# A change to a kernel

A Trainium2 kernel in Tile. Each change is traced through the code before it is run; then its result is given, and at the end why.

## The inputs

From the reference program:

~~~python
D_MODEL = 2048
BATCH = 1
SEQ = 256
DEPTH = 1
ATTN_HEADS = 8
HEAD_DIM = 128
ATTN_WIDTH = ATTN_HEADS * HEAD_DIM
CONV_WIDTH = D_MODEL // 2
CONV_K = 3
MOBA_BLOCK = 256
MOBA_TOP_K = 3
QUERY_CHUNK = 64
D_FF = 4 * D_MODEL
PLE_DIM = 256
RMS_EPS = 1e-6
IN_SIZES = (ATTN_WIDTH, ATTN_WIDTH, ATTN_WIDTH, CONV_WIDTH, CONV_WIDTH, CONV_WIDTH, D_MODEL, D_MODEL)
IN_COLS = sum(IN_SIZES)
kernel_name = 'hybrid_moba_shortconv_block'
_drawn_inputs = setup_inputs
def setup_inputs(seed: int = 0) -> dict:
    key = jax.random.key(seed)
    ks = jax.random.split(key, 16)
    f32 = jnp.float32
    def nrm(k, shape, scale):
        return jax.random.normal(k, shape, f32) * scale
    def gain(k, shape):
        return 1.0 + 0.05 * jax.random.normal(k, shape, f32)
    return {
        'x': nrm(ks[0], (BATCH, SEQ, D_MODEL), 1.0),
        'p': nrm(ks[1], (DEPTH, BATCH, SEQ, PLE_DIM), 1.0),
        'g_mix': gain(ks[2], (DEPTH, D_MODEL)),
        'w_in': nrm(ks[3], (DEPTH, D_MODEL, IN_COLS), D_MODEL ** -0.5),
        'g_q': gain(ks[4], (DEPTH, HEAD_DIM)),
        'g_k': gain(ks[5], (DEPTH, HEAD_DIM)),
        'w_conv': nrm(ks[6], (DEPTH, CONV_K, CONV_WIDTH), CONV_K ** -0.5),
        'w_attn_out': nrm(ks[7], (DEPTH, ATTN_WIDTH, D_MODEL), ATTN_WIDTH ** -0.5),
        'w_conv_out': nrm(ks[8], (DEPTH, CONV_WIDTH, D_MODEL), CONV_WIDTH ** -0.5),
        'w_o': nrm(ks[9], (DEPTH, D_MODEL, D_MODEL), D_MODEL ** -0.5),
        'g_mlp': gain(ks[10], (DEPTH, D_MODEL)),
        'w_up': nrm(ks[11], (DEPTH, D_MODEL, D_FF), D_MODEL ** -0.5),
        'w_down': nrm(ks[12], (DEPTH, D_FF, D_MODEL), D_FF ** -0.5),
        'g_ple': gain(ks[13], (DEPTH, D_MODEL)),
        'w_ple_gate': nrm(ks[14], (DEPTH, D_MODEL, D_MODEL), D_MODEL ** -0.5),
        'w_ple_proj': nrm(ks[15], (DEPTH, PLE_DIM, D_MODEL), PLE_DIM ** -0.5),
    }
def setup_inputs(seed=0):
    import zlib
    import numpy as np
    out = dict(_drawn_inputs(seed))
    spreads = {}
    factors = {'g_q': 8.0, 'g_k': 8.0, 'g_ple': 23.076}
    for name, (base, spread) in spreads.items():
        noise = np.random.default_rng([zlib.crc32(name.encode()), seed]).standard_normal(out[name].shape)
        drawn = base * np.exp(spread * noise) if base else spread * noise
        out[name] = __import__('jax').numpy.asarray(drawn.astype(out[name].dtype))
    for name, factor in factors.items():
        out[name] = (out[name] * factor).astype(out[name].dtype)
    return out
~~~

## The kernel

This version passes the check below. Parts that the changes do not touch are left out, as marked.

~~~python
from contextlib import ExitStack
import concourse.bass as bass
import concourse.tile as tile
from concourse import mybir
from concourse.masks import make_causal_mask, make_identity
from concourse._compat import with_exitstack
F32 = mybir.dt.float32
F32R = mybir.dt.float32r
BF16 = mybir.dt.bfloat16
AF = mybir.ActivationFunctionType
ALU = mybir.AluOpType
AX = mybir.AxisListType
PSUM = bass.MemoryType.PSUM
N_SLOT = 44
N_PART = 17
P = 128
S = 256
D = 2048
NT = S // P
HEADS = 8
HD = 128
CW = 512
KU = 4
UNIT = 2048
HALF = UNIT // 2
EPS = 1e-6
SCALE = HD ** -0.5
MASKED = -3.0e38
G_MIX, G_MLP, G_PLE, G_Q, G_K, W_CONV = 0, 16, 32, 48, 49, 50
N_VEC = W_CONV + 24
@with_exitstack
def hybrid_block_kernel(ctx: ExitStack, tc: tile.TileContext, ins: dict, out: bass.AP):
    nc = tc.nc
    const = ctx.enter_context(tc.tile_pool(name="const", bufs=1))
    wp = ctx.enter_context(tc.tile_pool(name="wp", bufs=N_PART))
    bp = ctx.enter_context(tc.tile_pool(name="bp", bufs=N_SLOT))
    sm = ctx.enter_context(tc.tile_pool(name="sm", bufs=2))
    pp = ctx.enter_context(tc.tile_pool(name="pp", bufs=1, space=PSUM))
    dram = ctx.enter_context(tc.tile_pool(name="dram", bufs=1, space=bass.MemoryType.DRAM))
    def slot(shape, dtype, name):
        return bp.tile(shape, dtype, tag="slot", name=name)
    banks = {"acc": [0, 1, 2, 3, 4, 5], "tr": [6, 7]}
    def psum(kind, shape, name):
        i = banks[kind].pop(0)
        banks[kind].append(i)
        return pp.tile(shape, F32, tag=f"b{i}", name=name)
    def bank(name):
        return psum("acc", [P, CW], name)
    ordered = [False]
    last_split = {}
    def behind(ins):
        prev = last_split[ins.ins.engine]
        order = mybir.DependencyInfo(mybir.DependencyClass.NoSync, mybir.DependencyReason.DATA)
        tc.add_manual_dep(ins.ins, prev, order, reason="behind")
    def inorder(ins):
        return tc.keep_in_program_order(ins) if ordered[0] else ins
    def act(*args, **kw):
        return inorder(nc.scalar.activation(*args, **kw))
    def mm(*args, **kw):
        return inorder(nc.tensor.matmul(*args, **kw))
    ordered_loads = [True]
    def load(*args):
        dma = nc.sync.dma_start(*args)
        return tc.keep_in_program_order(dma) if ordered[0] or ordered_loads[0] else dma
    class vec_ops:
        def __getattr__(self, name):
            return lambda *args, **kw: inorder(getattr(nc.vector, name)(*args, **kw))
    dve = vec_ops()
    vec = const.tile([P, N_VEC], F32, name="vec")
    nc.scalar.dma_start(vec, ins["vec"])
    zero = const.tile([P, CW], BF16, name="zero")
    dve.memset(zero, 0.0)
    idle = psum("tr", [P, CW], "idle")
    for _ in range(9):
        mm(idle, zero[:, :P], zero, start=True, stop=True)
    half = const.tile([P, 8], F32, name="half")
    dve.memset(half, -0.5)
    warm = const.tile([P, 8], F32, name="warm")
    act(warm, half, AF.Copy)
    ident = const.tile([P, P], F32, name="ident")
    make_identity(nc, ident)
    ones = const.tile([P, P], F32, name="ones")
# ... lines 83 to 87 left out
    def col(i):
        return vec[:, i:i + 1]
    def rsqrt_mean(dst, sumsq, n, k):
        dve.tensor_scalar(dst, sumsq, 1.0 / n, EPS, op0=ALU.mult, op1=ALU.add)
        nc.gpsimd.tensor_tensor(dst, dst, half[:, :k], op=ALU.pow)
    def high(hi, src):
        act(hi, src, AF.Copy)
    def low(lo, src, hi):
        dve.tensor_sub(lo, src, hi.bitcast(F32))
    def split(hi, lo, src, gain=None):
        if gain is None:
            pair = act(hi, src, AF.Copy), dve.tensor_sub(lo, src, hi.bitcast(F32))
            last_split.update((i.ins.engine, i.ins.name) for i in pair)
        else:
            act(hi, src, AF.Copy, scale=gain)
            dve.scalar_tensor_tensor(lo, src, gain, hi.bitcast(F32), op0=ALU.mult, op1=ALU.subtract)
    def xsplit(xs, k, src, gain=None, room=None):
        x = slot([P, 2, S], F32R, "x") if room is None else room
        split(x[:, 0, :], x[:, 1, :], src, gain)
        xs[k] = x
    def room(name):
        return wp.tile([P, HALF], F32R, tag="room", name=name)
    pending = []
    def run_pending(n):
        for _ in range(min(n, len(pending))):
            pending.pop(0)()
    def split_half(raw, step=HALF, between=None):
        hi = room("w_hi")
        lo = room("w_lo")
        for i in range(0, HALF, step):
            if between:
                between(i // step)
            split(hi[:, i:i + step], lo[:, i:i + step], raw[:, i:i + step])
        return hi, lo
    def load_unit(w):
        raw = wp.tile([P, UNIT], F32, tag="raw", name="raw", bufs=4)
        load(raw, w)
        return [split_half(raw[:, h * HALF:(h + 1) * HALF]) for h in range(2)]
    def load_half(w):
        raw = wp.tile([P, HALF], F32, tag="raw", name="raw", bufs=4)
        load(raw, w)
        return split_half(raw)
    def load_rows(w):
        raw = wp.tile([P, UNIT], F32, tag="raw", name="raw", bufs=4)
        load(raw.rearrange("p (n f) -> p n f", n=4), w.rearrange("n p f -> p n f"))
        src = raw.rearrange("p (n k m) -> p k n m", n=4, k=KU)
        halves = []
        for h in range(2):
            hi = room("w_hi")
            lo = room("w_lo")
            view = [t.rearrange("p (k n m) -> p k n m", n=4, k=2) for t in (hi, lo)]
            for j in range(2):
                split(view[0][:, j], view[1][:, j], src[:, 2 * h + j])
            halves.append((hi, lo))
        return halves
    def rows(units, xs, name, pops=1):
        nu = len(units)
        ps = [bank(f"ps_{name}_{t}") for t in range(NT)]
        for u, unit in enumerate(units):
            wt = unit()
            for j in range(KU):
                k = KU * u + j
                hi, lo = (p[:, (j % 2) * CW:(j % 2 + 1) * CW] for p in wt[j // 2])
                for t in range(NT):
                    xh, xl = (xs[k][:, i, t * P:(t + 1) * P] for i in range(2))
                    mm(ps[t], xh, hi, start=k == 0, stop=False)
                    mm(ps[t], xh, lo, start=False, stop=False)
                    mm(ps[t], xl, hi, start=False, stop=k == KU * nu - 1)
            run_pending(pops)
        return ps
    def qkv(c, loader=load_unit):
        return [lambda u=u: loader(ins["w_qkv"][c, u]) for u in range(4)]
    def tiles(wname, n, us=range(4)):
        w = ins[wname]
        return [lambda u=u: load_rows(w[n:n + 4, :, u * CW:(u + 1) * CW]) for u in us]
    def tile_of(wt, part, i):
        return wt[i // 8][part][:, (i % 8) * P:(i % 8 + 1) * P]
    def cols(wt, xs, name, at=0, nk=16, flush=None, ps=None):
        ps = bank(f"ps_{name}") if ps is None else ps
        def high(k):
            mm(ps, tile_of(wt, 0, at + k), xs[k].rearrange("p a s -> p (a s)"), start=k == 0, stop=k == nk - 1)
        for k in range(nk - 1):
            if k == flush:
                run_pending(len(pending))
            high(k)
        for k in range(nk):
            mm(ps[:, S:], tile_of(wt, 1, at + k), xs[k][:, 0, :], start=False, stop=False)
        high(nk - 1)
        return ps
    def summed(wt, xs, name, at=0, nk=16):
        ps = bank(f"ps_{name}")
        for k in range(nk):
            for part, i in ((0, 0), (0, 1), (1, 0)):
                mm(ps[:, :S], tile_of(wt, part, at + k), xs[k][:, i, :], start=(k, part, i) == (0, 0, 0), stop=k == nk - 1 and part == 1)
        return ps
    def total(dst, ps):
        act(dst, ps[:, S:], AF.Copy)
        dve.tensor_add(dst, ps[:, :S], dst)
    def temp(name):
        return sm.tile([P, S], F32, tag="temp", name=name, bufs=14)
    def square_sum(ss, i, src):
        if i == 0:
            act(ss, src, AF.Square)
        else:
            sq = slot([P, 2, S], F32, "sq")
            act(sq, src, AF.Square)
            dve.tensor_add(ss, ss, sq)
    def rstd_columns(ss, name, n=2):
        ps = psum("tr", [P, NT], f"ps_ss_{name}")
        for t in range(NT):
            for i in range(n):
                mm(ps[:, t:t + 1], ss[:, i, t * P:(t + 1) * P], ones[:, 0:1], start=i == 0, stop=i == n - 1)
        rstd = const.tile([P, NT], F32, name=f"rstd_{name}")
        rsqrt_mean(rstd, ps, D, NT)
        return rstd
    def one_part(ss):
        dve.tensor_add(ss[:, 0, :], ss[:, 0, :], ss[:, 1, :])
    def rstd_diag(rstd, name):
        diag = slot([P, NT, P], F32, f"diag_{name}")
        for t in range(NT):
            dve.tensor_scalar_mul(diag[:, t, :], ident, rstd[:, t:t + 1])
        return diag
    def rstd_rows(diag, name, tag="rstd_row"):
        ps = psum("tr", [P, S], f"ps_rstd_{name}")
        mm(ps, ones, diag.rearrange("p t s -> p (t s)"), start=True, stop=True)
        row = const.tile([P, S], F32, tag=tag, name=f"rstd_row_{name}")
        act(row, ps, AF.Copy)
        return row
    xT, st0, xraw = {}, {}, {}
    ss0 = slot([P, 2, S], F32, "ss0")
    def load_x(u, k=None):
        if u not in xraw:
            xraw[u] = slot([P, 2, S], F32, f"x_{u}")
        src = ins["xT"][u].rearrange("p (k s) -> p k s", s=S)
        if k is None:
            load(xraw[u], src)
        else:
            load(xraw[u][:, k, :], src[:, k, :])
    def first_chunks(chunks, names):
        ps = [[bank(f"ps_{name}_{t}") for t in range(NT)] for name in names]
        wt, raw = {}, {}
        ordered[0] = True
        def load_w(k, c):
            raw[k, c] = slot([P, CW], F32, "raw_first")
            load(raw[k, c], ins["w_qkv"][chunks[c], k // KU][:, k % KU * CW:(k % KU + 1) * CW])
        def product(c, k):
            hi, lo = (p[:, k % 2 * CW:(k % 2 + 1) * CW] for p in wt[c, k // 2])
            for i, w in ((0, hi), (0, lo), (1, hi)):
                for t in range(NT):
                    mm(ps[c][t], xT[k][:, i, t * P:(t + 1) * P], w, start=k == 0 and (i, w) == (0, hi), stop=k == 15 and i == 1)
        def parts(c, k):
            if k % 2 == 0:
                wt[c, k // 2] = room("w_hi"), room("w_lo")
            return [p[:, k % 2 * CW:(k % 2 + 1) * CW] for p in wt[c, k // 2]]
        def load_k(k):
            if k == 0:
                load_w(0, 0)
                load_x(0, 0)
                load_w(0, 1)
                load_w(0, 2)
                load_x(0, 1)
            elif k < 16:
                for c in range(3):
                    load_w(k, c)
                if k % 2 == 1 and k < 15:
                    load_x(k // 2 + 1)
# ... lines 254 to 286 left out
    def tokens(ps, name):
        parts = []
        for t in range(NT):
            raw = slot([P, CW], F32, f"{name}_{t}")
            act(raw, ps[t], AF.Copy, scale=st0["col"][:, t:t + 1])
            parts.append(raw)
        return parts
    def qk_evac(ps, name):
        parts = tokens(ps, name)
        ssq = sm.tile([P, NT, 4], F32, tag="ssqh", name=f"ssq_{name}")
        for t in range(NT):
            junk = sm.tile([P, HD], F32, tag="junk", name="junk", bufs=1)
            for h in range(4):
                act(junk, parts[t][:, h * HD:(h + 1) * HD], AF.Square, accum_out=ssq[:, t, h:h + 1])
        rinv = sm.tile([P, NT, 4, 1], F32, tag="rinvh", name=f"rinv_{name}")
# ... lines 302 to 309 left out
        return rows_out
    def turn_out(dst, src, room=None):
        blocks = slot(src.shape, F32, "blocks") if room is None else room
        dve.transpose(blocks, src)
        nc.gpsimd.dma_start(dst, blocks if len(dst.shape) == 2 else blocks.rearrange("t (h c) -> t h c", c=S))
    def turn_in(dst, src):
        blocks = src.rearrange("(a i) (n b j) -> b i n a j", i=32, b=4, j=32)
        for b in range(4):
            nc.gpsimd.dma_start(dst[b * 32:(b + 1) * 32].rearrange("i n (a j) -> i n a j", j=32), blocks[b])
    def turned_room(name, tokens=S, columns=CW):
        return dram.tile([tokens, columns], F32, name=name)
    attnT, heads = {}, {}
    def head(h):
        c = h // 4
        o = (h % 4) * HD
        st = {}
        def fetch():
            st["qk"] = slot([P, 2, S], F32, f"qkT_{h}")
            for i, src in enumerate((qs[c], ks[c])):
                turn_in(st["qk"][:, i:i + 1, :], src[:, o:o + HD])
        def scores():
# ... lines 331 to 338 left out
            nmax = sm.tile([P, NT], F32, tag="nmax", name=f"nmax_{h}")
            den = sm.tile([P, NT], F32, tag="den", name=f"den_{h}")
# ... lines 341 to 350 left out
        def values():
            pT = st["pT"]
            ps = psum("tr", [P, S], f"ps_o_{h}")
            mm(ps, vs[c][0][:, o:o + HD], pT[:, 0:2, :], start=True, stop=False)
            mm(ps[:, P:], vs[c][1][:, o:o + HD], pT[:, 2, :], start=False, stop=True)
            xsplit(attnT, h, ps)
# ... lines 357 to 380 left out
    def conv(j):
        u, cb = (t[:, j % 2, :] for t in turned_c[j // 2])
        y = temp("y")
        behind(act(y, u, AF.Copy, scale=col(W_CONV + 16 + j)))
        for d, w in ((1, 8), (2, 0)):
            behind(dve.scalar_tensor_tensor(y[:, d:], u[:, :S - d], col(W_CONV + w + j), y[:, d:], op0=ALU.mult, op1=ALU.add))
        behind(dve.tensor_mul(y, y, cb))
        xsplit(convT, j, y)
    def turned_tiles(parts, name, room=None):
        out = dram.tile([2, S, S], F32, name=f"turned_{name}")
        for t in range(NT):
            turn_out(out[:, t * P:(t + 1) * P, :].rearrange("h t c -> t h c"), parts[t])
        halves = []
        for i in range(2):
            halves.append(slot([P, 2, S], F32, f"{name}_{i}") if room is None else room[:, 2 * i:2 * i + 2, :])
            turn_in(halves[i], out[i])
        return halves
    for q in range(2):
        u = tokens(rows(tiles("w_in", 8 + 4 * q), xT, f"cc_{q}"), f"u_{q}")
        ps = rows(tiles("w_in", 16 + 4 * q), xT, f"cx_{q}")
        for t in range(NT):
            dve.scalar_tensor_tensor(u[t], ps[t], st0["col"][:, t:t + 1], u[t], op0=ALU.mult, op1=ALU.mult)
        u = turned_tiles(u, f"uT_{q}", wp.tile([P, 4, S], F32, tag="room", name="uT"))
        cb = tokens(rows(tiles("w_in", 4 * q), xT, f"cb_{q}"), f"cb_{q}")
        for i, pair in enumerate(zip(u, turned_tiles(cb, f"cbT_{q}"))):
            turned_c[2 * q + i] = pair
    pending.extend([none] * 10)
    for j in range(4, 8):
        pending.extend((lambda j=j: conv(j), none))
    def transposed(n, src, done):
        ps = psum("tr", [P, 2, S], f"tr_{n}")
        for i in range(2):
            o = (n + i) % 4 * P
            for t in range(NT):
                nc.tensor.transpose(ps[:, i, t * P:(t + 1) * P], src[t][:, o:o + P], ident)
        done(n, ps)
    mT, m_raw = {}, {}
    def split_m(n, src):
        room = wp.tile([P, 2, 2, S], F32R, tag="room", name="x_m") if n < 4 else None
        for i in range(2):
            xsplit(mT, n + i, src[i], room=None if room is None else room[:, i])
    def fetch_m(n, src):
        m_raw[n] = [temp(f"m_{n + i}") for i in range(2)]
        for i in range(2):
            o = (n + i) % 4 * P
            turn_in(m_raw[n][i].unsqueeze(1), src[:, o:o + P])
    for c in range(4):
        gates = []
# ... lines 429 to 435 left out
        for i, xs in enumerate((attnT, convT)):
# ... lines 437 to 452 left out
    def add_to_r(n, src):
        dst = r[n // 2][:, n % 2, :]
        for i in range(2):
            dve.tensor_add(dst, src[:, i * S:(i + 1) * S], dst)
# ... lines 457 to 461 left out
    r_kept = [dram.tile([P, 2, S], F32, tag=f"r{u}", name=f"r_kept_{u}") for u in range(8)]
    for n in range(16):
        add_to_r(n, cols(load_unit(ins["w_o"][n]), mT, f"o_{n}", flush=12))
        xsplit(hT, n, r[n // 2][:, n % 2, :], col(G_MLP + n))
        if n % 2 == 1:
            square_sum(ss1, n // 2, r[n // 2])
            if n == 15:
                one_part(ss1)
            nc.gpsimd.dma_start(r_kept[n // 2], r[n // 2])
    LEAD = 6
    N_GROUP, GROUP = 8, 3
    N_BOTH = N_GROUP * GROUP
    hP = {}
    uT, u_raw, wS, sums, wU, evac = {}, {}, {}, {}, {}, {}
    banks["acc"], banks["tr"] = [4, 5, 6], [2, 3]
    prod = {}
    units = [("up", i) for i in range(64)] + [("dn", (3, n)) for n in range(8, 16)]
    NU = len(units)
    units += [("pg", (n, n + 1, h)) for h in (1, 0) for n in range(0, LEAD, 2)]
    gates = {}
    items = []
    for i in range(N_GROUP):
        for side in ((0, 1), (1, 0))[i % 2]:
            items += [(side, j) for j in range(GROUP * i, GROUP * (i + 1))]
    items += [(0, j) for j in range(N_BOTH, 32)]
    first_of, last_of, seen, run = set(), set(), set(), []
    for a, b in zip([None] + items, items):
        if a is None or a[0] != b[0]:
            first_of.add(b)
            if a:
                last_of.add(a)
    FIRST = 5
    PAUSES = 4
    staged = {g: [] for g in range(-2, NU + 4)}
    g, pauses = FIRST - 1, 0
    for a in items[:-1]:
        g = max(g + 1, 2 * a[1] + 3)
        if a in first_of and pauses < PAUSES and items.index(a) > 2 * GROUP:
            pauses += 1
            g += 1
        if a[1] >= N_BOTH:
            left = len(items) - 1 - items.index(a)
            g = max(g, NU - 4 - 2 * left)
        staged[g] = [(a, x) for x in range(4)]
    assert g < NU - 3
    staged[NU - 3], staged[NU - 2] = [[(items[-1], x) for x in xs] for xs in ((0, 1), (2, 3))]
    def gate_part(n, wt, ks, first):
        ps = gates[n]
        def high_part(k):
            mm(ps, wt[0][:, k % 8 * P:(k % 8 + 1) * P], hP[k].rearrange("p a s -> p (a s)"), start=first and k == ks[0], stop=not first and k == ks[-1])
        last = 2 if first else 1
        for k in ks[:-last]:
            high_part(k)
        for k in ks:
            mm(ps[:, S:], wt[1][:, k % 8 * P:(k % 8 + 1) * P], hP[k][:, 0, :], start=False, stop=False)
        for k in ks[-last:]:
            high_part(k)
    def load_raw(g):
        if g < len(units) and g not in wU:
            kind, i = units[g]
            wU[g] = [wp.tile([P, UNIT], F32, tag="raw", name="raw", bufs=4)]
            if kind == "pg":
                for k, n in enumerate(i[:2]):
                    load(wU[g][0][:, k * HALF:(k + 1) * HALF], ins["w_ple_gate"][n][:, i[2] * HALF:(i[2] + 1) * HALF])
            else:
                load(wU[g][0], ins["w_up"][i] if kind == "up" else ins["w_down"][16 * i[0] + i[1]])
    def half_tiles(name):
        return tuple(room(f"{name}_{t}") for t in ("hi", "lo"))
    def unit_half(g, h):
        if g >= len(units):
            return (lambda: None,) * 2
        raw = wU[g][0][:, h * HALF:(h + 1) * HALF]
        hi, lo = half_tiles("w")
        wU[g].append((hi, lo))
        return lambda: high(hi, raw), lambda: low(lo, raw, hi)
    def load_pair(a):
        side, j = a
        q, k, n0 = j // 8, 2 * (j % 8), 8 * side
        raw = wp.tile([P, 4, CW], F32, tag="raw", name="raw_s", bufs=4)
        for i, (n, d) in enumerate(((0, 0), (4, 1), (4, 0), (0, 1))):
            n += 16 * q + n0
            src = ins["w_down"][n:n + 4, :, (k + d) * P:(k + d + 1) * P]
            load(raw[:, i, :].rearrange("p (n m) -> p n m", n=4), src.rearrange("n p m -> p n m"))
        wS[a] = {"raw": raw}
    def sum_u(j):
        a11, a12, a21, a22 = (u_raw[2 * j + k][:, t * P:(t + 1) * P] for t in range(2) for k in range(2))
        s = slot([P, 4, P], F32, "s_raw")
        dve.tensor_add(s[:, 0, :], a21, a22)
        dve.tensor_sub(s[:, 1, :], s[:, 0, :], a11)
        dve.tensor_sub(s[:, 2, :], a11, a21)
        dve.tensor_sub(s[:, 3, :], a12, s[:, 1, :])
        return s
    def evacuated(ps, name, scale=None):
        st = slot([P, CW], F32, name)
        if scale is None:
            act(st, ps, AF.Copy)
        else:
            act(st, ps, AF.Copy, scale=scale)
        return st
    def keep(w, names, hi, lo):
        for i, name in enumerate(names):
            w[name] = hi[:, i * CW:(i + 1) * CW], lo[:, i * CW:(i + 1) * CW]
    def make(a, xs, between):
        w, j = wS[a], a[1]
        raw = w["raw"]
        flat = "p a f -> p (a f)"
        if 0 in xs:
            new = j not in sums
            if new:
                s = sum_u(j)
                sums[j] = tuple(slot([P, 4, P], F32R, f"s_{i}") for i in range(2))
            sh, sl = sums[j]
            for i in range(4):
                w[f"S{i + 1}"] = sh[:, i, :], sl[:, i, :]
            hi, lo = half_tiles("b")
            keep(w, ("B11", "B22"), hi, lo)
            src = raw[:, 0:2, :].rearrange(flat)
            high(hi, src)
            if new:
                high(sh, s)
            low(lo, src, hi)
            b21 = w["B21"] = tuple(slot([P, CW], F32R, f"b21_{n}") for n in range(2))
            between()
            high(b21[0], raw[:, 3, :])
            dve.tensor_sub(raw[:, 0:3:2, :], raw[:, 0:2, :], raw[:, 2:3, :].to_broadcast([P, 2, CW]))
            dve.tensor_add(raw[:, 1, :], raw[:, 1, :], raw[:, 0, :])
            low(b21[1], raw[:, 3, :], b21[0])
            if new:
                low(sl, s, sh)
            hi, lo = half_tiles("t13")
            keep(w, ("T1", "T3"), hi, lo)
            src = raw[:, 0:3:2, :]
            view = [t.rearrange("p (a f) -> p a f", a=2) for t in (hi, lo)]
            high(view[0], src)
            w["t24"] = lambda: dve.tensor_sub(raw[:, 3, :], raw[:, 1, :], raw[:, 3, :])
            if 3 in xs:
                w.pop("t24")()
            low(view[1], src, view[0])
        else:
            between()
        if 3 in xs:
            if "t24" in w:
                w.pop("t24")()
            hi, lo = half_tiles("t24")
            keep(w, ("T2", "T4"), hi, lo)
            src = raw[:, 1:4:2, :]
            view = [t.rearrange("p (a f) -> p a f", a=2) for t in (hi, lo)]
            high(view[0], src)
            low(view[1], src, view[0])
    PRODUCTS = ((("P1", "A11", "B11", 0, 3), ("P3", "S4", "B22", 0, 3)),
                (("P5", "S1", "T1", 0, 3), ("P7", "S3", "T3", 0, 2)),
                (("P7", "S3", "T3", 2, 3), ("P2", "A12", "B21", 0, 3)),
                (("P6", "S2", "T2", 0, 3), ("P4", "A22", "T4", 0, 3)))
    NAMES = ("P1", "P5", "P3", "P7", "P2", "P6", "P4")
    def products(a, x):
        j = a[1]
        for name, left, b, n0, n1 in PRODUCTS[x]:
            if a in first_of and n0 == 0:
                prod[name] = pp.tile([P, CW], F32, tag=f"b{int(name[1]) - 1}", name=name)
            if left[0] == "A":
                at = slice((int(left[1]) - 1) * P, int(left[1]) * P)
                xs = [uT[2 * j + int(left[2]) - 1][:, h, at] for h in range(2)]
            else:
                xs = wS[a][left]
            for n in range(n0, n1):
                mm(prod[name], xs[n == 2], wS[a][b][n == 1], start=a in first_of and n == 0, stop=(a in last_of or a == items[-1]) and n == 2)
    parts = {(side, name): dram.tile([P, CW], F32, tag=f"part_{side}_{name}", name=f"part_{side}_{name}") for side in range(2) for name in NAMES}
    stored = set()
    def store(side, name):
        st = evacuated(prod[name], "part")
        how = {"accum_op": ALU.add} if (side, name) in stored else {}
        stored.add((side, name))
        nc.gpsimd.dma_start(parts[side, name], st, **how)
    def scaled(dst, src, by, plus):
        dve.scalar_tensor_tensor(dst, src, by, plus, op0=ALU.mult, op1=ALU.add)
    summed_parts, turned_parts = {}, {}
    def fetch_parts(side):
        a, b = summed_parts[side] = [wp.tile([P, 4, CW], F32, tag="raw", name="raw_p", bufs=4) for _ in range(2)]
        for t, names in ((a, NAMES[:4]), (b, NAMES[4:])):
            for i, name in enumerate(names):
                load(t[:, i, :], parts[side, name])
    def sum_parts(side):
        a, b = summed_parts[side]
        (p1, p5, p3, p7), (p2, p6, p4, z) = ([t[:, i, :] for i in range(4)] for t in (a, b))
        act(z, p1, AF.Copy, scale=up0)
        act(p1, p1, AF.Copy, scale=up1)
        scaled(p2, p2, up0, z)
        scaled(z, p5, down0, z)
        scaled(p3, p3, up0, z)
        scaled(p7, p7, up1, p1)
        scaled(p7, p6, up1, p7)
        scaled(p3, p6, up0, p3)
        scaled(p4, p4, down1, p7)
        scaled(p5, p5, down1, p7)
        summed_parts[side] = ((p2, p3), (p4, p5))
    def turn_parts(side):
        for h in range(2):
            room = turned_parts[side, h] = dram.tile([2, S, S], F32, name=f"turned_s_{side}_{h}")
            for t in range(NT):
                turn_out(room[:, t * P:(t + 1) * P, :].rearrange("h t c -> t h c"), summed_parts[side][t][h])
    def add_parts(side):
        for u in range(4 * side, 4 * side + 4):
            st = slot([P, 2, S], F32, "part_in")
            turn_in(st, turned_parts[side, u % 4 // 2][u % 2])
            nc.gpsimd.dma_start(r_kept[u], st, accum_op=ALU.add)
    def up_sum(k, st):
        a = u_raw[k] = temp("a")
        dve.tensor_add(a, st[:, :S], st[:, S:])
    def up_high(k):
        act(u_raw[k], u_raw[k], AF.Relu)
        act(u_raw[k], u_raw[k], AF.Square)
        if k % 2 == 0 and k < 2 * N_BOTH:
            uT[k] = sm.tile([P, 2, P], F32R, tag="temp", name="x_first", bufs=14)
        else:
            uT[k] = slot([P, 2, S], F32R, "x")
        high(uT[k][:, 0, :], u_raw[k][:, :uT[k].shape[2]])
    def up_low(k):
        low(uT[k][:, 1, :], u_raw[k][:, :uT[k].shape[2]], uT[k][:, 0, :])
    def enter_high(n):
        hP[n] = slot([P, 2, S], F32R, "x")
        act(hP[n][:, 0, :], r[n // 2][:, n % 2, :], AF.Copy, scale=col(G_PLE + n))
    def enter_low(n):
        x = hP[n]
        dve.scalar_tensor_tensor(x[:, 1, :], r[n // 2][:, n % 2, :], col(G_PLE + n), x[:, 0, :].bitcast(F32), op0=ALU.mult, op1=ALU.subtract)
    squares = {}
    def square(u):
        squares[u] = slot([P, 2, S], F32, "sq") if squares else ss2
        act(squares[u], r[u], AF.Square)
    def add_square(u):
        if squares[u] is not ss2:
            dve.tensor_add(ss2, ss2, squares[u])
    def dn_done(q, n, st):
        y = temp("y_dn")
        dve.tensor_add(y, st[:, :S], st[:, S:])
        dve.tensor_mul(y, y, row1)
        to = r[n // 2][:, n % 2, :]
        if n < 12:
            nc.gpsimd.dma_start(to, y, accum_op=ALU.add)
        else:
            dve.tensor_add(to, to, y)
    def load_r(u):
        r[u] = slot([P, 2, S], F32, f"r_{u}")
        nc.gpsimd.dma_start(r[u], r_kept[u])
    fetching = {NU - 12: 0, NU - 10: 1}
    summing = {NU - 11: 0, NU - 9: 1}
    for g in range(2):
        load_raw(g)
        for h in range(2):
            for work in unit_half(g, h):
                work()
    load_raw(2)
    made = 1
    ended = None
    for g in range(NU):
        kind, i = units[g]
        ordered[0] = g > 1
        if g in (5, 7):
            banks["acc"] = [7, 5] if g == 5 else [7]
        reach = 1 if FIRST <= g < NU - 7 else 2
        load_raw(g + reach + 1)
        for a, x in staged[g + 1 if g >= 1 else g]:
            if x == 0:
                load_pair(a)
        if g in fetching:
            fetch_parts(fetching[g])
        for u in {NU - 7: (4, 5, 6, 7), NU - 5: (0, 1), NU - 4: (2, 3)}.get(g, ()):
            load_r(u)
        if g == NU - 3:
            ss2 = slot([P, 2, S], F32, "ss2")
        if g == NU - 2:
            praw = slot([P, 2, S], F32, "p")
            load(praw, ins["pT"].rearrange("p (k s) -> p k s", s=S))
        xs = hT if kind == "up" else {k: uT[16 * i[0] + k] for k in range(16)}
        ps = cols(wU[g][1:], xs, f"{kind}_{g}")
        if g == 0:
            rstd1 = rstd_columns(ss1, "mlp", 1)
            scales = const.tile([P, 2 * NT], F32, name="scales")
            dve.tensor_mul(scales[:, :NT], rstd1, rstd1)
            dve.tensor_scalar_mul(scales[:, NT:], scales[:, :NT], -1.0)
            up0, up1, down0, down1 = (scales[:, t:t + 1] for t in range(2 * NT))
        if g == 1:
            row1 = rstd_rows(rstd_diag(scales, "mlp"), "mlp")
        done = [n for n in range(g) if n in evac] if g > 1 else []
        ups = [units[n][1] for n in done if units[n][0] == "up"]
        for n in done:
            if units[n][0] == "up":
                up_sum(units[n][1], evac.pop(n))
        halves = []
        while made < g + reach:
            made += 1
            load_raw(made)
            halves += [(made, 0), (made, 1)]
        early = halves if staged[g] else halves[:1]
        for h in early:
            on_act, on_dve = unit_half(*h)
            on_act()
            on_dve()
        for k in ups:
            up_high(k)
        for k in ups:
            up_low(k)
        for n in done:
            if units[n][0] == "dn":
                dn_done(*units[n][1], evac.pop(n))
        if ended is not None:
            for name in NAMES:
                store(ended[0], name)
            ended = None
        taken = []
        def take():
            if not taken:
                taken.append(evacuated(ps, kind))
        late = kind == "up" and i == 63
        if staged[g]:
            a = staged[g][0][0]
            make(a, [x for _, x in staged[g]], (lambda: None) if g == NU - 1 else take)
        for h in halves[len(early):]:
            for work in unit_half(*h):
                work()
        if g in summing:
            sum_parts(summing[g])
            turn_parts(summing[g])
            add_parts(summing[g])
        entering = {NU - 2: (8, 9), NU - 1: (10, 11, 12, 13, 14)}.get(g, ())
        for n in entering:
            enter_high(n)
            if n % 2 == 1:
                square(n // 2)
        if g == NU - 1:
            p1 = [evacuated(prod["P1"], "p1", by) for by in (up0, up1)]
        for n in entering:
            enter_low(n)
        if g == NU - 1:
            d, e = (slot([P, CW], F32, n) for n in "de")
            scaled(d, prod["P5"], down0, p1[0])
            scaled(e, prod["P3"], up0, d)
        take()
        evac[g] = taken[0]
        if late:
            up_sum(i, evac.pop(g))
            up_high(i)
            up_low(i)
        for a, x in staged[g - 1]:
            products(a, x)
            if a in last_of and x == 3:
                ended = a
    half_of = {(n, h): (NU + n // 2 + (1 - h) * LEAD // 2, n % 2) for n in range(LEAD) for h in range(2)}
    def half_gate(n, h):
        g, i = half_of[n, h]
        if h == 1:
            gates[n] = bank(f"ps_pg_{n}")
        gate_part(n, wU[g][1 + i], range(8 * h, 8 * h + 8), h == 1)
    def prepare(n, h):
        g, i = half_of[n, h]
        if i == 0 and g not in wU:
            load_raw(g)
        return unit_half(g, i)
    def split_gate(n, h):
        for work in prepare(n, h):
            work()
    turned = {}
    def turn(n, m):
        transposed(n, m, lambda n, ps: turned.update({n // 2: ps}))
    def end_r(u):
        dve.tensor_add(r[u], turned[u], r[u])
        for n in (2 * u, 2 * u + 1):
            enter_high(n)
        square(u)
    def enter(u):
        for n in (2 * u, 2 * u + 1):
            enter_low(n)
# ... lines 833 to 847 left out
    def gate_high(n, h):
        do, low_part[n, h] = prepare(n, h)
        do()
# ... lines 851 to 922 left out
def _chunks(w):
    import numpy as _np
    k, n = w.shape
    w = w.reshape(k // (KU * P), KU, P, n // CW, CW).transpose(3, 0, 2, 1, 4)
    return _np.ascontiguousarray(w).reshape(n // CW, k // (KU * P), P, UNIT)
def _tiles(w):
    import numpy as _np
    k, n = w.shape
    w = w.reshape(k // D, 16, P, n // P, P).transpose(0, 3, 2, 1, 4)
    return _np.ascontiguousarray(w).reshape(-1, P, UNIT)
def kernel(**inputs):
# ... lines 934 to 937 left out
    def pairs(v):
        t = v.T.reshape(-1, 2, P, S).transpose(0, 2, 1, 3)
        return _np.ascontiguousarray(t).reshape(-1, P, 2 * S)
# ... lines 941 to 952 left out
    ins = {
        k: nc.dram_tensor(f"in_{k}_dram", v.shape, mybir.dt.from_np(v.dtype), kind="ExternalInput").ap()
        for k, v in lay.items()
    }
    out = nc.dram_tensor("out_dram", (D, S), F32, kind="ExternalOutput").ap()
# ... lines 958 to 962 left out
~~~

## The check

Each version is built for the chip and then run in the instruction-level simulator with its race detector on. The run must end, and the outputs must be finite and agree with the reference within bounds. A version can fail by a data race, a semaphore race, a deadlock, NaN or inf, wrong values, a read of memory that it has not written, or a refusal by the build. The simulator fills memory that was never written with NaN and refuses most reads of bytes that still belong to an earlier tile. Tile gives a tile its slot at its first write; tiles of one tag take their slots in the order in which the code first writes them, while other ready work may be reordered; a deadlock over slots is found when the kernel is built.

## Change 1, to the kernel above

~~~diff
--- before.py
+++ after.py
@@ -12,7 +12,7 @@
 AX = mybir.AxisListType
 PSUM = bass.MemoryType.PSUM
 N_SLOT = 44
-N_PART = 17
+N_PART = 8
 P = 128
 S = 256
 D = 2048
@@ -105,15 +105,13 @@
         x = slot([P, 2, S], F32R, "x") if room is None else room
         split(x[:, 0, :], x[:, 1, :], src, gain)
         xs[k] = x
-    def room(name):
-        return wp.tile([P, HALF], F32R, tag="room", name=name)
     pending = []
     def run_pending(n):
         for _ in range(min(n, len(pending))):
             pending.pop(0)()
     def split_half(raw, step=HALF, between=None):
-        hi = room("w_hi")
-        lo = room("w_lo")
+        hi = wp.tile([P, HALF], F32R, tag="hi", name="w_hi")
+        lo = wp.tile([P, HALF], F32R, tag="lo", name="w_lo")
         for i in range(0, HALF, step):
             if between:
                 between(i // step)
@@ -133,8 +131,8 @@
         src = raw.rearrange("p (n k m) -> p k n m", n=4, k=KU)
         halves = []
         for h in range(2):
-            hi = room("w_hi")
-            lo = room("w_lo")
+            hi = wp.tile([P, HALF], F32R, tag="hi", name="w_hi")
+            lo = wp.tile([P, HALF], F32R, tag="lo", name="w_lo")
             view = [t.rearrange("p (k n m) -> p k n m", n=4, k=2) for t in (hi, lo)]
             for j in range(2):
                 split(view[0][:, j], view[1][:, j], src[:, 2 * h + j])
@@ -184,7 +182,7 @@
         act(dst, ps[:, S:], AF.Copy)
         dve.tensor_add(dst, ps[:, :S], dst)
     def temp(name):
-        return sm.tile([P, S], F32, tag="temp", name=name, bufs=14)
+        return sm.tile([P, S], F32, tag="temp", name=name, bufs=10)
     def square_sum(ss, i, src):
         if i == 0:
             act(ss, src, AF.Square)
@@ -237,7 +235,7 @@
                     mm(ps[c][t], xT[k][:, i, t * P:(t + 1) * P], w, start=k == 0 and (i, w) == (0, hi), stop=k == 15 and i == 1)
         def parts(c, k):
             if k % 2 == 0:
-                wt[c, k // 2] = room("w_hi"), room("w_lo")
+                wt[c, k // 2] = tuple(wp.tile([P, HALF], F32R, tag=n, name=f"w_{n}") for n in ("hi", "lo"))
             return [p[:, k % 2 * CW:(k % 2 + 1) * CW] for p in wt[c, k // 2]]
         def load_k(k):
             if k == 0:
@@ -400,7 +398,7 @@
         ps = rows(tiles("w_in", 16 + 4 * q), xT, f"cx_{q}")
         for t in range(NT):
             dve.scalar_tensor_tensor(u[t], ps[t], st0["col"][:, t:t + 1], u[t], op0=ALU.mult, op1=ALU.mult)
-        u = turned_tiles(u, f"uT_{q}", wp.tile([P, 4, S], F32, tag="room", name="uT"))
+        u = turned_tiles(u, f"uT_{q}", wp.tile([P, 4, S], F32, tag="t", name="uT", bufs=2))
         cb = tokens(rows(tiles("w_in", 4 * q), xT, f"cb_{q}"), f"cb_{q}")
         for i, pair in enumerate(zip(u, turned_tiles(cb, f"cbT_{q}"))):
             turned_c[2 * q + i] = pair
@@ -416,7 +414,7 @@
         done(n, ps)
     mT, m_raw = {}, {}
     def split_m(n, src):
-        room = wp.tile([P, 2, 2, S], F32R, tag="room", name="x_m") if n < 4 else None
+        room = wp.tile([P, 2, 2, S], F32R, tag="t", name="x_m", bufs=2) if n < 4 else None
         for i in range(2):
             xsplit(mT, n + i, src[i], room=None if room is None else room[:, i])
     def fetch_m(n, src):
@@ -469,7 +467,7 @@
                 one_part(ss1)
             nc.gpsimd.dma_start(r_kept[n // 2], r[n // 2])
     LEAD = 6
-    N_GROUP, GROUP = 8, 3
+    N_GROUP, GROUP = 6, 4
     N_BOTH = N_GROUP * GROUP
     hP = {}
     uT, u_raw, wS, sums, wU, evac = {}, {}, {}, {}, {}, {}
@@ -491,20 +489,15 @@
             if a:
                 last_of.add(a)
     FIRST = 5
-    PAUSES = 4
+    HALVED = {(0, 0), (0, 9)}
     staged = {g: [] for g in range(-2, NU + 4)}
-    g, pauses = FIRST - 1, 0
-    for a in items[:-1]:
-        g = max(g + 1, 2 * a[1] + 3)
-        if a in first_of and pauses < PAUSES and items.index(a) > 2 * GROUP:
-            pauses += 1
+    g = FIRST
+    for a in items:
+        assert g >= 2 * a[1] + 3
+        for xs in ((0, 1), (2, 3)) if a in HALVED or a[1] >= N_BOTH else ((0, 1, 2, 3),):
+            staged[g] = [(a, x) for x in xs]
             g += 1
-        if a[1] >= N_BOTH:
-            left = len(items) - 1 - items.index(a)
-            g = max(g, NU - 4 - 2 * left)
-        staged[g] = [(a, x) for x in range(4)]
-    assert g < NU - 3
-    staged[NU - 3], staged[NU - 2] = [[(items[-1], x) for x in xs] for xs in ((0, 1), (2, 3))]
+    assert g == NU - 1
     def gate_part(n, wt, ks, first):
         ps = gates[n]
         def high_part(k):
@@ -525,8 +518,8 @@
                     load(wU[g][0][:, k * HALF:(k + 1) * HALF], ins["w_ple_gate"][n][:, i[2] * HALF:(i[2] + 1) * HALF])
             else:
                 load(wU[g][0], ins["w_up"][i] if kind == "up" else ins["w_down"][16 * i[0] + i[1]])
-    def half_tiles(name):
-        return tuple(room(f"{name}_{t}") for t in ("hi", "lo"))
+    def half_tiles(name, spare=False):
+        return tuple(wp.tile([P, HALF], F32R, tag="t" if spare else t, name=f"{name}_{t}", bufs=2 if spare else None) for t in ("hi", "lo"))
     def unit_half(g, h):
         if g >= len(units):
             return (lambda: None,) * 2
@@ -561,14 +554,14 @@
     def keep(w, names, hi, lo):
         for i, name in enumerate(names):
             w[name] = hi[:, i * CW:(i + 1) * CW], lo[:, i * CW:(i + 1) * CW]
-    def make(a, xs, between):
+    def make(a, xs, evacuate):
         w, j = wS[a], a[1]
         raw = w["raw"]
         flat = "p a f -> p (a f)"
+        fresh = None
         if 0 in xs:
-            new = j not in sums
-            if new:
-                s = sum_u(j)
+            if j not in sums:
+                fresh = sum_u(j)
                 sums[j] = tuple(slot([P, 4, P], F32R, f"s_{i}") for i in range(2))
             sh, sl = sums[j]
             for i in range(4):
@@ -577,42 +570,44 @@
             keep(w, ("B11", "B22"), hi, lo)
             src = raw[:, 0:2, :].rearrange(flat)
             high(hi, src)
-            if new:
-                high(sh, s)
+            fill()
+            if fresh is not None:
+                high(sh, fresh)
+            fill()
             low(lo, src, hi)
+            fill(len(filling))
+            evacuate()
+        if 2 in xs:
             b21 = w["B21"] = tuple(slot([P, CW], F32R, f"b21_{n}") for n in range(2))
-            between()
             high(b21[0], raw[:, 3, :])
+        if 0 in xs:
             dve.tensor_sub(raw[:, 0:3:2, :], raw[:, 0:2, :], raw[:, 2:3, :].to_broadcast([P, 2, CW]))
+        if 2 in xs:
             dve.tensor_add(raw[:, 1, :], raw[:, 1, :], raw[:, 0, :])
             low(b21[1], raw[:, 3, :], b21[0])
-            if new:
-                low(sl, s, sh)
-            hi, lo = half_tiles("t13")
-            keep(w, ("T1", "T3"), hi, lo)
-            src = raw[:, 0:3:2, :]
-            view = [t.rearrange("p (a f) -> p a f", a=2) for t in (hi, lo)]
-            high(view[0], src)
-            w["t24"] = lambda: dve.tensor_sub(raw[:, 3, :], raw[:, 1, :], raw[:, 3, :])
-            if 3 in xs:
-                w.pop("t24")()
-            low(view[1], src, view[0])
-        else:
-            between()
-        if 3 in xs:
-            if "t24" in w:
-                w.pop("t24")()
-            hi, lo = half_tiles("t24")
-            keep(w, ("T2", "T4"), hi, lo)
-            src = raw[:, 1:4:2, :]
-            view = [t.rearrange("p (a f) -> p a f", a=2) for t in (hi, lo)]
-            high(view[0], src)
-            low(view[1], src, view[0])
+            dve.tensor_sub(raw[:, 3, :], raw[:, 1, :], raw[:, 3, :])
+        if fresh is not None:
+            low(sl, fresh, sh)
+        halves = "p (a f) -> p a f"
+        if 0 in xs:
+            t13 = w["t13"] = half_tiles("t13")
+            keep(w, ("T1", "T3"), *t13)
+            view = [t.rearrange(halves, a=2) for t in t13]
+            high(view[0], raw[:, 0:3:2, :])
+            low(view[1], raw[:, 0:3:2, :], view[0])
+        if 2 in xs:
+            t24 = half_tiles("t24", items.index(a) % 2 == 0)
+            keep(w, ("T2", "T4"), *t24)
+            view = [t.rearrange(halves, a=2) for t in t24]
+            high(view[0], raw[:, 1:4:2, :])
+            if 0 not in xs:
+                evacuate()
+            low(view[1], raw[:, 1:4:2, :], view[0])
     PRODUCTS = ((("P1", "A11", "B11", 0, 3), ("P3", "S4", "B22", 0, 3)),
                 (("P5", "S1", "T1", 0, 3), ("P7", "S3", "T3", 0, 2)),
                 (("P7", "S3", "T3", 2, 3), ("P2", "A12", "B21", 0, 3)),
                 (("P6", "S2", "T2", 0, 3), ("P4", "A22", "T4", 0, 3)))
-    NAMES = ("P1", "P5", "P3", "P7", "P2", "P6", "P4")
+    NAMES = ("P1", "P3", "P5", "P7", "P2", "P6", "P4")
     def products(a, x):
         j = a[1]
         for name, left, b, n0, n1 in PRODUCTS[x]:
@@ -620,7 +615,8 @@
                 prod[name] = pp.tile([P, CW], F32, tag=f"b{int(name[1]) - 1}", name=name)
             if left[0] == "A":
                 at = slice((int(left[1]) - 1) * P, int(left[1]) * P)
-                xs = [uT[2 * j + int(left[2]) - 1][:, h, at] for h in range(2)]
+                k = 2 * j + int(left[2]) - 1
+                xs = [uT[k][:, h, at] if k in uT else first_half(k)[:, h, :] for h in range(2)]
             else:
                 xs = wS[a][left]
             for n in range(n0, n1):
@@ -634,49 +630,63 @@
         nc.gpsimd.dma_start(parts[side, name], st, **how)
     def scaled(dst, src, by, plus):
         dve.scalar_tensor_tensor(dst, src, by, plus, op0=ALU.mult, op1=ALU.add)
-    summed_parts, turned_parts = {}, {}
-    def fetch_parts(side):
-        a, b = summed_parts[side] = [wp.tile([P, 4, CW], F32, tag="raw", name="raw_p", bufs=4) for _ in range(2)]
-        for t, names in ((a, NAMES[:4]), (b, NAMES[4:])):
-            for i, name in enumerate(names):
-                load(t[:, i, :], parts[side, name])
-    def sum_parts(side):
-        a, b = summed_parts[side]
-        (p1, p5, p3, p7), (p2, p6, p4, z) = ([t[:, i, :] for i in range(4)] for t in (a, b))
-        act(z, p1, AF.Copy, scale=up0)
-        act(p1, p1, AF.Copy, scale=up1)
-        scaled(p2, p2, up0, z)
-        scaled(z, p5, down0, z)
-        scaled(p3, p3, up0, z)
-        scaled(p7, p7, up1, p1)
-        scaled(p7, p6, up1, p7)
-        scaled(p3, p6, up0, p3)
-        scaled(p4, p4, down1, p7)
-        scaled(p5, p5, down1, p7)
-        summed_parts[side] = ((p2, p3), (p4, p5))
-    def turn_parts(side):
-        for h in range(2):
-            room = turned_parts[side, h] = dram.tile([2, S, S], F32, name=f"turned_s_{side}_{h}")
-            for t in range(NT):
-                turn_out(room[:, t * P:(t + 1) * P, :].rearrange("h t c -> t h c"), summed_parts[side][t][h])
-    def add_parts(side):
-        for u in range(4 * side, 4 * side + 4):
-            st = slot([P, 2, S], F32, "part_in")
-            turn_in(st, turned_parts[side, u % 4 // 2][u % 2])
-            nc.gpsimd.dma_start(r_kept[u], st, accum_op=ALU.add)
+    ORDER = ("P5", "P4", "P2", "P3", "P1", "P7", "P6")
+    jobs = []
+    def fetch_part(side, h):
+        t = wp.tile([P, 8, S], F32, tag="raw", name="raw_p", bufs=4)
+        for i, name in enumerate(ORDER):
+            load(t[:, i, :], parts[side, name][:, h * S:(h + 1) * S])
+        p5, p4, p2, p3, p1, p7, p6, z = (t[:, i, :] for i in range(8))
+        out = [turned_room(f"turned_s_{side}_{h}_{i}", columns=S) for i in range(2)]
+        def first():
+            act(z, p1, AF.Copy, scale=up0)
+            act(p1, p1, AF.Copy, scale=up1)
+        def turn():
+            blocks = wp.tile([P, 4, S], F32, tag="t", name="blocks", bufs=2)
+            dve.transpose(blocks.rearrange("p a s -> p (a s)"), t[:, 0:4, :].rearrange("p a s -> p (a s)"))
+            for i, half in ((2, 0), (3, 0), (1, 1), (0, 1)):
+                nc.gpsimd.dma_start(out[i in (0, 3)][half * P:(half + 1) * P, :], blocks[:, i, :])
+            for i in range(2):
+                u = 4 * side + 2 * i + h
+                st = slot([P, 2, S], F32, "part_in")
+                turn_in(st, out[i])
+                nc.gpsimd.dma_start(r_kept[u], st, accum_op=ALU.add)
+        jobs.extend((
+            first,
+            lambda: (scaled(p2, p2, up0, z), scaled(z, p5, down0, z)),
+            lambda: (scaled(p3, p3, up0, z), scaled(p7, p7, up1, p1)),
+            lambda: (scaled(p7, p6, up1, p7), scaled(p3, p6, up0, p3)),
+            lambda: (scaled(p4, p4, down1, p7), scaled(p5, p5, down1, p7)),
+            turn,
+        ))
+    filling = []
+    def fill(n=1):
+        for _ in range(min(n, len(filling))):
+            store(*filling.pop(0))
+    firsts = {}
+    def first_half(k):
+        return firsts[k // 4][:, k % 4 // 2]
     def up_sum(k, st):
         a = u_raw[k] = temp("a")
         dve.tensor_add(a, st[:, :S], st[:, S:])
+    def up_parts(k):
+        if k in uT:
+            return uT[k], u_raw[k]
+        return first_half(k), u_raw[k][:, :P]
     def up_high(k):
         act(u_raw[k], u_raw[k], AF.Relu)
+        fill()
         act(u_raw[k], u_raw[k], AF.Square)
-        if k % 2 == 0 and k < 2 * N_BOTH:
-            uT[k] = sm.tile([P, 2, P], F32R, tag="temp", name="x_first", bufs=14)
-        else:
+        fill()
+        if k % 2 or k >= 2 * N_BOTH:
             uT[k] = slot([P, 2, S], F32R, "x")
-        high(uT[k][:, 0, :], u_raw[k][:, :uT[k].shape[2]])
+        elif k % 4 == 0:
+            firsts[k // 4] = slot([P, 2, 2, P], F32R, "x_first")
+        x, src = up_parts(k)
+        high(x[:, 0, :], src)
     def up_low(k):
-        low(uT[k][:, 1, :], u_raw[k][:, :uT[k].shape[2]], uT[k][:, 0, :])
+        x, src = up_parts(k)
+        low(x[:, 1, :], src, x[:, 0, :])
     def enter_high(n):
         hP[n] = slot([P, 2, S], F32R, "x")
         act(hP[n][:, 0, :], r[n // 2][:, n % 2, :], AF.Copy, scale=col(G_PLE + n))
@@ -702,8 +712,7 @@
     def load_r(u):
         r[u] = slot([P, 2, S], F32, f"r_{u}")
         nc.gpsimd.dma_start(r[u], r_kept[u])
-    fetching = {NU - 12: 0, NU - 10: 1}
-    summing = {NU - 11: 0, NU - 9: 1}
+    fetching = {NU - 18: (1, 0), NU - 16: (1, 1), NU - 13: (0, 0), NU - 11: (0, 1)}
     for g in range(2):
         load_raw(g)
         for h in range(2):
@@ -717,14 +726,14 @@
         ordered[0] = g > 1
         if g in (5, 7):
             banks["acc"] = [7, 5] if g == 5 else [7]
-        reach = 1 if FIRST <= g < NU - 7 else 2
+        reach = 1 if FIRST <= g < NU - 8 else 2
         load_raw(g + reach + 1)
-        for a, x in staged[g + 1 if g >= 1 else g]:
+        for a, x in staged[g + 1]:
             if x == 0:
                 load_pair(a)
         if g in fetching:
-            fetch_parts(fetching[g])
-        for u in {NU - 7: (4, 5, 6, 7), NU - 5: (0, 1), NU - 4: (2, 3)}.get(g, ()):
+            fetch_part(*fetching[g])
+        for u in {NU - 8: (4, 5, 6, 7), NU - 5: (0, 1), NU - 4: (2, 3)}.get(g, ()):
             load_r(u)
         if g == NU - 3:
             ss2 = slot([P, 2, S], F32, "ss2")
@@ -743,45 +752,34 @@
             row1 = rstd_rows(rstd_diag(scales, "mlp"), "mlp")
         done = [n for n in range(g) if n in evac] if g > 1 else []
         ups = [units[n][1] for n in done if units[n][0] == "up"]
-        for n in done:
-            if units[n][0] == "up":
-                up_sum(units[n][1], evac.pop(n))
+        for k in ups:
+            up_sum(k, evac.pop(done.pop(0)))
         halves = []
         while made < g + reach:
             made += 1
             load_raw(made)
             halves += [(made, 0), (made, 1)]
-        early = halves if staged[g] else halves[:1]
-        for h in early:
+        for h in halves:
             on_act, on_dve = unit_half(*h)
             on_act()
+            fill()
             on_dve()
         for k in ups:
             up_high(k)
         for k in ups:
             up_low(k)
         for n in done:
-            if units[n][0] == "dn":
-                dn_done(*units[n][1], evac.pop(n))
-        if ended is not None:
-            for name in NAMES:
-                store(ended[0], name)
-            ended = None
+            dn_done(*units[n][1], evac.pop(n))
         taken = []
         def take():
             if not taken:
                 taken.append(evacuated(ps, kind))
-        late = kind == "up" and i == 63
         if staged[g]:
-            a = staged[g][0][0]
-            make(a, [x for _, x in staged[g]], (lambda: None) if g == NU - 1 else take)
-        for h in halves[len(early):]:
-            for work in unit_half(*h):
-                work()
-        if g in summing:
-            sum_parts(summing[g])
-            turn_parts(summing[g])
-            add_parts(summing[g])
+            make(staged[g][0][0], [x for _, x in staged[g]], take)
+        fill(len(filling))
+        take()
+        for _ in range(min(2, len(jobs))):
+            jobs.pop(0)()
         entering = {NU - 2: (8, 9), NU - 1: (10, 11, 12, 13, 14)}.get(g, ())
         for n in entering:
             enter_high(n)
@@ -795,16 +793,16 @@
             d, e = (slot([P, CW], F32, n) for n in "de")
             scaled(d, prod["P5"], down0, p1[0])
             scaled(e, prod["P3"], up0, d)
-        take()
         evac[g] = taken[0]
-        if late:
+        if kind == "up" and i == 63:
             up_sum(i, evac.pop(g))
             up_high(i)
             up_low(i)
         for a, x in staged[g - 1]:
             products(a, x)
             if a in last_of and x == 3:
-                ended = a
+                filling.extend((a[0], name) for name in NAMES)
+    assert not jobs
     half_of = {(n, h): (NU + n // 2 + (1 - h) * LEAD // 2, n % 2) for n in range(LEAD) for h in range(2)}
     def half_gate(n, h):
         g, i = half_of[n, h]
~~~

### Trace

1. Hunks in order.
- `N_PART` 17 to 8. Tag "room" is replaced by tags "hi" and "lo" (8 each) and "t" (bufs=2) in `split_half`, `load_rows`, `parts`, `turned_tiles`, `split_m`.
- `temp` goes from 14 to 10 buffers.
- `N_GROUP, GROUP` become 6, 4. `HALVED` replaces `PAUSES`, and the `staged` loop is rewritten with an assert.
- `half_tiles` gains `spare`; `make` is reordered and split by `0 in xs` and `2 in xs`; `NAMES` is reordered.
- `products` takes left halves from `first_half(k)` (slot tag).
- `fetch_part` and `jobs` replace `fetch_parts`, `sum_parts`, `turn_parts` and `add_parts`. `fill` and `filling` replace `ended`.
- `up_high` and `up_low` use `firsts`.
- In the main loop, `fetching` is at NU-18, -16, -13 and -11; `reach` switches to 2 at NU-8; all `halves` come before `make`; two jobs run per trip.

2. Space. Before: 17 x 4 KiB of room plus 14 x 1 KiB of temp is 82 KiB. After: 8 x 4 + 8 x 4 + 2 x 4 = 72 KiB, plus 10 of temp, is 82 KiB. `blocks` [P,4,S] and `x_m` are 4 KiB, `raw_p` [P,8,S] is 8 KiB and `x_first` [P,2,2,P] is 2 KiB, so each fits its tag. The total is unchanged.

3. Do the asserts on the schedule hold? NU = 64 + 8 = 72. Items: 48 on both sides plus 8, which is 56. Trips: 48 + 2 (HALVED) + 16 = 66, so g ends at 5 + 66 = 71 = NU-1. The tightest are (0,3) at 9 >= 9, (1,7) at 17 >= 17 and (0,31) at 69 >= 65. The tail is (0,24) at 55,56; (0,25) at 57,58; (0,26) at 59,60; (0,27) at 61,62; (0,28) at 63,64; (0,29) at 65,66. All asserts hold.

4. Does `make` in two halves keep its operands? With xs = [0,1], B11/B22, the `tensor_sub` and T1/T3 are made. With [2,3], B21 is read from `raw[:, 3, :]` before that row is overwritten, and row 1 adds row 0, which still holds the difference. `products` with x = 2 needs T3 and B21, and x = 3 needs T2/T4; `products` runs one trip after `make`. Values agree.

5. Can tags "hi"/"lo" run out? At trip g, unit g+1 holds 2, the previous item 2 or 3 and the new item 3 or 2, because `items.index(a) % 2 == 0` sends every second t24 to "t". That makes 7, with unit g freed by `cols`, issued earlier in the trip. At g = 7, just after the halved (0,0): units 7 and 8 hold 4, the old t13 holds 1 and (0,1) holds 3, which is 8. It fits.

6. Are stores ahead of bank reuse? `last_of` fills `filling` at the end of a trip, `fill(len(filling))` empties it in the next, and the next run's `products` come at the end of that trip. For (1,23), made at 50, products come at 51 and stores at 52; `fetch_part(1, 0)` comes at 54. The order is right.

7. When do jobs end? Each `fetch_part` adds six, and each trip pops two. (1,0): 54, 55, 56. (1,1): 57, 58, 59. (0,0), fetched at 59: 60, 61, 62. (0,1), fetched at 61: 63, 64, 65. `assert not jobs` holds. `turn`, the last reader of `t`, runs for (0,1) at the end of trip 65, so that `raw_p` stays live until then.

8. Do four "raw" buffers suffice for units, pairs and `raw_p`?
- Trip 54: wU56 and pair (0,24) take freed slots; `raw_p` waits for wU55's split or for pair (0,23)'s `make`, both in trip 54 and dependent on nothing newer. Fine.
- Trip 56: wU58 takes wU56's slot (split at 55); pair (0,25) waits for wU57's split; `raw_p` (1,1) waits for pair (0,24). Fine.
- Trip 61: wU62, wU63, pair (0,27) and `raw_p` (0,0) are live; `raw_p` (0,1) takes wU62's slot after its split. Fine.
- Trip 62: wU64 waits for wU63's split; pair (0,28) waits for pair (0,27) or `raw_p` (0,0), both done by the end of 62. Fine.
- Trip 63: reach is 1 (63 < 64), so `load_raw(65)`; unit 64 is split, and `made` is 64. `staged[64]` has no x = 0, so no pair is loaded.

9. Trip 64, where `reach = 1 if FIRST <= g < NU - 8 else 2` gives 2 again. Beforehand wU65, pair (0,28) and `raw_p` (0,1) are live and one slot is free. The writes to tag "raw", in code order:
- `load_raw(g + reach + 1)` is wU67 and takes the free slot (wU64's).
- `load_pair` for `staged[65]` is pair (0,29). All four are full, so it waits; the first to be released is wU65, split in this trip.
- `while made < g + reach` (64 < 66) appends the halves of 65, then calls `load_raw(66)`, which was never loaded before: trip 63 loaded 65 and trip 64 asked for 67.

wU66 therefore comes third. Once 65 is split, the slots hold wU67, pair (0,29), pair (0,28) and `raw_p` (0,1).

10. Which of those four can be freed before unit 66 is split? wU67 is split at trip 65. Pair (0,29) is read by `make` at 65 and 66. `raw_p` (0,1) is read by jobs at 64 and by `turn` at 65. Pair (0,28) is read by `make(a, [2, 3], take)` in trip 64, as `high(b21[0], raw[:, 3, :])` and the lines after it.

The order within trip 64 is `for h in halves:` with `on_act()`, `on_dve()` for (65,0), (65,1), (66,0), (66,1), and only later `make`. `ordered[0] = g > 1` sends `act` and `dve` through `tc.keep_in_program_order`, so the second half of `make` cannot move ahead of `high(hi, raw)` for unit 66. That waits for wU66's load, the load waits for a slot, and the first slot to be released needs that `make`: a cycle.

11. Could another order break it? `load` is also kept in program order, and tiles of a tag are first written in code order, so wU66 cannot overtake wU67 or pair (0,29). The removed `early = halves if staged[g] else halves[:1]` offers no escape, as trip 64 is staged anyway. The former schedule switched at 65 with nothing staged there (its last single-step items fall on 64 and 66), so it held wU66, wU68, pair 66 and wU67: exactly four. The new one has an item in its second half plus a live `raw_p`, which is one too many.

12. Other places. `tensor_tensor`-style operands and accumulating DMAs in `fetch_part` stay in SBUF and DRAM and on gpsimd, where the Trainium skill puts accumulation during DMA. The transpose of `t[:, 0:4, :]` is in blocks of 32, SBUF to SBUF. `firsts` entries are written by `up_high` at k % 4 == 0, before k+2 uses the other half. Left-out parts of `first_chunks` and `finish` are not judged.

13. Weighing. Values, space and PSUM order close. The slot cycle at trip 64 rests on printed lines and fixed program order, so it is certain on every schedule, and it would be met at build time, before any value is compared. The forecast is a deadlock over the "raw" tag.

Verdict before the run: it deadlocks (chance of passing: 6 in 100).

### Result

The version deadlocked.

~~~text
DeadlockException: Deadlock detected!
Tile ps_dn_65_11914 (needed by I-11915, InstMatmult from kernel.py::60) is waiting for a slot of tag 'b7' of pool 'pp' (bufs=1); all of that tag's slots are held by ps_dn_64_11834.
Tile raw_11867 (needed by I-11868, InstDMACopy from kernel.py::63) is waiting for a slot of tag 'raw' (without tag= or offset=, a tile's tag is its name) of pool 'wp' (bufs=4); all of that tag's slots are held by raw_11819, raw_p_11538, raw_s_11632, raw_s_11821.
If the tiles on a line above must be live at the same time, raise bufs= for their tag or give some of them another tag.
  line 956, in kernel: with tile.TileContext(nc) as tc:
~~~

## Trying a fix

Steps 9 and 10 found this: raw_11867 is wU66; raw_11819, raw_s_11821, raw_s_11632 and raw_p_11538 are wU67, pair (0,29), pair (0,28) and `raw_p` (0,1). ps_dn_65 only waits behind it. The repair must delay the look-ahead beyond trip 64.

~~~diff
--- before.py
+++ after.py
@@ -727,5 +727,5 @@
         if g in (5, 7):
             banks["acc"] = [7, 5] if g == 5 else [7]
-        reach = 1 if FIRST <= g < NU - 8 else 2
+        reach = 1 if FIRST <= g < NU - 7 else 2
         load_raw(g + reach + 1)
         for a, x in staged[g + 1]:
~~~

Trip 64 loads wU66 into the free slot, and pair (0,29) follows wU65's split. At 65, wU68 takes pair (0,28)'s slot and wU67 takes wU66's, so no load waits for later work. Pair (0,30) at 66 follows `turn`. Tags "hi" and "lo" peak at eight each, at trip 67. `made` still reaches 73. Wrong values or a race hidden by the failed build remain the main risk. Chance of passing: 85 in 100.

The patched version passed the check.

The pass confirms that the cycle is gone, with the values intact; the patched version was not run on a chip. It cures the fault and gives up the two-unit look-ahead of trip 64: unit 66 is now loaded before pair (0, 29) and split at 65. The count of eight at trip 67 holds. At trip 65, `load_raw(g + reach + 1)` still asks for unit 68 before unit 67; there the order does no harm, because unit 67 can take unit 66's slot once that is split. The try's sentence that the repair must delay the look-ahead is too strong. By the same count, asking for unit 66 before unit 67 at trip 64 also breaks the cycle: wU66 takes the free slot, wU67 takes wU65's and pair (0, 29) takes wU66's, each after the split of the unit that held it.

## Why change 1 failed

The rule is Tile's: tiles of one tag are first written in code order, and each needs a slot. The engine order comes from the code, where `inorder` keeps a `make` behind the splits above it. Before the change, and again after the patch, the skip fell at trip 65. In the original a pair was requested there, for trip 66, but nothing was staged at 65 and the `raw_p` tiles were finished, so four slots sufficed. After the patch no pair is requested at 65, because `staged[66]` has no x = 0, and pair (0, 28) has freed its slot.

On a chip. The build stops while the instructions are being ordered, so no program exists and nothing reaches a chip.

The trace in hindsight. The forecast was right, by the right cause. A detail of step 3 is false, without bearing on the verdict: (0, 31) at 69 >= 65 has four trips to spare and is not among the tightest, while (0, 11) at 26 >= 25, (1, 15) at 34 >= 33, (0, 19) at 42 >= 41 and (1, 23) at 50 >= 49 have only one. Steps 9 and 10 decide it, and hold. Recounted: 66 staged trips from 5 to 70; (0, 28) at 63 and 64; (0, 29) at 65 and 66; the last jobs at 63, 64 and 65; 82 KiB before and after. Step 5 counts eight at trip 7 by including unit 7, which by its own rule `cols` frees; without it the count is six: two for unit 8, one for the old t13 and three for (0, 1). Step 5 also counts only trips with one unit split ahead; with two ahead, trip 67 of the patched version reaches eight (units 68 and 69 hold four, pair (0, 29) two and pair (0, 30) two), which still fits. Step 10 took the effect of `tc.keep_in_program_order` from its name; the result supports it. The b7 wait went unforeseen; it follows from the same cycle. The trace named no second fault, and the pass of the patched version showed none. The remark that `first_chunks` and `finish` are left out did not bear on the verdict.

To carry over. Where a prefetch distance steps up inside a loop, list the first writes to its tag in code order for that one trip: a skipped unit that is loaded later, behind newer tiles, can need a slot that only work ordered after it will free.
